# A change to a kernel

A Trainium2 kernel in raw Bass for eight cores. Each change is traced through the code before it is run; then its result is given, and at the end why.

## The inputs

From the reference program:

~~~python
D_MODEL = 1024
BATCH = 4
SEQ = 4096
DEPTH = 1
DN_HEADS = 4
DN_HEAD_K = 128
DN_HEAD_V = 128
DN_CONV = 4
DN_CHUNK = 64
DF_HEADS = 4
DF_HEAD = 64
DF_BLOCK = 128
ROPE_THETA = 500000.0
ROPE_DIM = DF_HEAD // 4
FFN_DIM = 2816
FFN_CONV = 3
EPS = 1e-6
POS_OFFSET_MAX = 1024
DN_QK = DN_HEADS * DN_HEAD_K
DN_V = DN_HEADS * DN_HEAD_V
DF_QK = 2 * DF_HEADS * DF_HEAD
DF_V = DF_HEADS * 2 * DF_HEAD
MIX_WIDTH = DN_V + DF_V
IN_SIZES = (DN_QK, DN_QK, DN_V, DN_V, DN_HEADS, DN_HEADS, DF_QK, DF_QK, DF_V)
IN_WIDTH = sum(IN_SIZES)
IN_SPLITS = tuple(sum(IN_SIZES[:i + 1]) for i in range(len(IN_SIZES) - 1))
def setup_inputs(seed: int = 0) -> dict:
    key = jax.random.key(seed)
    ks = jax.random.split(key, 24)
    f32 = jnp.float32
    L = DEPTH
    def nrm(k, shape, scale):
        return jax.random.normal(k, shape, f32) * scale
    def gain(k, n):
        return 1.0 + 0.02 * jax.random.normal(k, (L, n), f32)
    x = jax.random.normal(ks[0], (BATCH, SEQ, D_MODEL), f32)
    offset = jax.random.randint(ks[1], (BATCH, 1), 0, POS_OFFSET_MAX, dtype=jnp.int32)
    positions = offset + jnp.arange(SEQ, dtype=jnp.int32)[None, :]
    dt = jnp.exp(jax.random.uniform(ks[2], (L, DN_HEADS), f32, math.log(1e-3), math.log(1e-1)))
    dn_dt_bias = dt + jnp.log(-jnp.expm1(-dt))
    dn_a_log = jnp.log(jax.random.uniform(ks[3], (L, DN_HEADS), f32, 1.0, 16.0))
    return {
        'x': x,
        'positions': positions,
        'norm1_w': gain(ks[4], D_MODEL),
        'w_in': nrm(ks[5], (L, D_MODEL, IN_WIDTH), D_MODEL ** -0.5),
        'dn_conv_w': nrm(ks[6], (L, DN_CONV, 2 * DN_QK + DN_V), DN_CONV ** -0.5),
        'dn_a_log': dn_a_log,
        'dn_dt_bias': dn_dt_bias,
        'dn_norm_w': gain(ks[7], DN_HEAD_V),
        'df_q_norm_w': gain(ks[8], DF_HEAD),
        'df_k_norm_w': gain(ks[9], DF_HEAD),
        'df_lambda_q1': nrm(ks[10], (L, DF_HEAD), 0.1),
        'df_lambda_k1': nrm(ks[11], (L, DF_HEAD), 0.1),
        'df_lambda_q2': nrm(ks[12], (L, DF_HEAD), 0.1),
        'df_lambda_k2': nrm(ks[13], (L, DF_HEAD), 0.1),
        'df_subln_w': gain(ks[14], 2 * DF_HEAD),
        'w_out': nrm(ks[15], (L, MIX_WIDTH, D_MODEL), MIX_WIDTH ** -0.5),
        'norm2_w': gain(ks[16], D_MODEL),
        'w_up': nrm(ks[17], (L, D_MODEL, 2 * FFN_DIM), D_MODEL ** -0.5),
        'ffn_conv_w': nrm(ks[18], (L, FFN_CONV, 2 * FFN_DIM), FFN_CONV ** -0.5),
        'ffn_conv_b': nrm(ks[19], (L, 2 * FFN_DIM), 0.02),
        'w_down': nrm(ks[20], (L, FFN_DIM, D_MODEL), FFN_DIM ** -0.5),
    }
~~~

## The kernel

This version passes the check below. Parts that the changes do not touch are left out, as marked.

~~~python
import contextlib
import math
import numpy as np
import ml_dtypes
import concourse.bass as bass
import concourse.mybir as mybir
from concourse.bass_utils import run_bass_kernel_spmd
F32 = mybir.dt.float32
BF16 = mybir.dt.bfloat16
I32 = mybir.dt.int32
F32R = mybir.dt.float32r
ALU = mybir.AluOpType
# ... lines 13 to 15 left out
NB = 32
OB0 = 15
NOB = 17
D = 1024
# ... lines 20 to 24 left out
    def __init__(self, sem, events, step=1):
        self.sem = sem
        self.at = {}
# ... lines 28 to 33 left out
        self.pools = {p: [[0.0, ()] for _ in range(n)] for p, n in pools.items()}
    def step(self, key, engine, ns, rank, after=(), banks=(), table=None, late=100):
        self.steps[key] = (engine, ns, rank, after, banks, table, late)
    def run(self):
        self.order, self.engine, self.bank, self.freed, self.end = {}, {}, {}, {}, {}
        steps = self.steps
        left, follow = {}, {}
        for key, (engine, ns, rank, after, banks, table, late) in steps.items():
# ... lines 42 to 101 left out
def build_program():
# ... lines 103 to 111 left out
    nw_d = din("nw", [2, D], F32)
# ... lines 113 to 119 left out
    P, A, V, G, SP = nc.tensor, nc.scalar, nc.vector, nc.gpsimd, nc.sync
# ... lines 121 to 125 left out
    def sb(stack, name, shape, dt, side=None):
        return stack.enter_context(nc.sbuf_tensor(name, shape, dt, side=side))
    def bufs(stack, name, n, shape, dt):
        return [sb(stack, "%s_%d" % (name, i), shape, dt) for i in range(n)]
# ... lines 130 to 158 left out
    ph = contextlib.ExitStack()
# ... lines 160 to 168 left out
    xnT = sb(ph, "xnT", [128, 8 * 512], BF16)
# ... lines 170 to 182 left out
    MR = bufs(ph, "MR", 3, [128, 1024], F32R)
# ... lines 184 to 211 left out
    mixB = sb(rs_, "mixB", [128, NOB * 512], BF16, side="right")
    at = contextlib.ExitStack()
    qTd = sb(at, "qTd", [128, 4 * 2048], BF16)
    qTh = sb(at, "qTh", [128, 4 * 4], BF16)
    kTd = sb(at, "kTd", [128, 4 * 4096], BF16)
    Vd = sb(at, "Vd", [128, NB * 512], BF16)
# ... lines 218 to 225 stand in the diff
    turn_in = bufs(ph, "turn_in", 2, [128, 512], BF16)
    turn_out = bufs(ph, "turn_out", 2, [128, 512], BF16)
    u1 = sb(ph, "u1", [128, 512], F32)
# ... lines 229 to 232 left out
    df_v = banks(ph, "dfv", 2)
    ph.close()
    ph = contextlib.ExitStack()
# ... lines 236 to 243 stand in the diff
    rms = sb(ph, "rms", [128, 512], F32)
    osqd = sb(ph, "osqd", [128, 512], BF16)
# ... lines 246 to 249 left out
    FT = [(0, 384), (384, 384), (768, 384), (1152, 384), (1536, 384), (1920, 128)]
    NFT = len(FT)
    fh = contextlib.ExitStack()
    HT0 = 16
    HTW = HT0 + 2048
    hnT = sb(fh, "hnT", [128, 8 * HTW], BF16)
# ... lines 256 to 278 stand in the diff
    fh.close()
    def wup(pas, i, w, k):
# ... lines 281 to 308 left out
    plan = Plan({"proj": 2, "core": 6})
# ... lines 310 to 314 left out
        tt = b // 4
        at = b - 6.5
# ... lines 317 to 324 left out
    for tt in TTS:
        at = 4 * tt - 4.8
# ... lines 327 to 372 left out
    for tt in TTS:
        e = end_of_tile(tt)
        old = [(s_, e) for s_ in ("kd", "E1", "E2", "qd", "X", "Su")] if tt >= 2 else []
        at = 4 * tt - 2.9
# ... lines 377 to 381 left out
        tt = c // 4
        k_in = [("mu", tt, cc) for cc in KC]
        q_in = [("mu", tt, cc) for cc in QC]
        at = c - 2.6
# ... lines 386 to 421 left out
        at = c - 0.3
# ... lines 423 to 439 left out
    on = {e: tally("dn_" + e, plan.order[e]) for e in ("pe", "act", "dve", "pool")}
    wdn_in = {w: sem("wdn_in_" + w) for w in "gkvqz"}
    wdn_first = {}
    for tt in TTS:
# ... lines 444 to 448 left out
    def done(*key):
        t = on[plan.engine[key]]
        return t.sem, t.at[key]
# ... lines 452 to 454 left out
    NDF = len(df_items)
    df_last = {tt: n for n, (tt, cc) in enumerate(df_items)}
    df_first = {tt: min(n for n in range(NDF) if df_items[n][0] == tt) for tt in TTS}
    def df_cols(n):
        tt, cc = df_items[n]
        return 510 if tt == 3 and cc < 4 else 0
    def v_blocks(n):
        at = {}
        for tt in TTS:
# ... lines 464 to 467 left out
    NGR = NDF // 4
# ... lines 469 to 483 left out
    turn_put = [sem("turn_put%d" % i) for i in range(2)]
    halo_zero = sem("halo_zero")
    xs_out = sem("xs_out")
# ... lines 487 to 491 left out
    df_pe = tally("df_pe", ev)
    ev = []
    df_walk(lambda n: ev.append(("sqd", n)), lambda n: ev.extend([("ln", n), ("rs", n)]), lambda b: ev.append(("v", b)), lambda g: None)
    df_act = tally("df_act", ev)
# ... lines 496 to 498 left out
    df_dve = tally("df_dve", ev)
# ... lines 500 to 503 left out
        tt, cc = df_items[4 * g]
# ... lines 505 to 510 left out
        tt, cc = df_items[n]
# ... lines 512 to 517 left out
    groups = [None] + [(hp, 512 * gq, 16 + 4 * gq) for hp in range(4) for gq in range(4)]
    NG = len(groups)
    pairs = [(g, kb) for g in range(1, NG) for kb in range(groups[g][2] + 4)]
# ... lines 521 to 526 stand in the diff
        g, kb = pairs[p]
        return max(0, (kb - groups[g][2]) * 128)
    def at_walk(halo_score, score, halo_value, value, den, ms):
# ... lines 530 to 533 left out
        for t in range(NP + 11):
            if t + 3 < NP:
# ... lines 536 to 538 left out
            if 1 <= t <= NP:
# ... lines 540 to 547 left out
    at_pe = tally("at_pe", ev)
    uses = [e for e in ev if e[0] not in ("O", "hO")]
    use_n = {e: n for n, e in enumerate(uses)}
    at_act = tally("at_act", [a for e in uses for a in {"hS": [("hP",)], "S": [("P",) + e[1:]], "den": [("dl",) + e[1:], ("dr",) + e[1:]], "ms": [("ml",) + e[1:], ("mr",) + e[1:]]}[e[0]]])
# ... lines 552 to 566 left out
    at_dve = tally("at_dve", ev)
# ... lines 568 to 587 left out
    w2_in = sem("w2_in")
# ... lines 589 to 591 left out
    hT_in = [sem("hT_in%d" % i) for i in range(2)]
    o_act = tally("o_act", [e for ob in range(NOB + 1) for e in
                            ([(s, ob) for s in ("sq", "ln", "rs")] if ob < NOB else []) + ([("hnT", 0)] if ob == 2 else [])])
    o_dve = tally("o_dve", [e for ob in range(NOB + 1) for e in
# ... lines 596 to 603 left out
        for pas in range(2):
# ... lines 605 to 616 left out
    ff_downs = [(pas, ob) for pas in range(2) for ob in range(16)]
# ... lines 618 to 622 left out
    f_act = tally("f_act", [e for n, p in enumerate(ff_pairs + [None]) for e in
                            ([("ac0",) + p, ("ac1",) + p] if p else []) + ([("sg",) + ff_pairs[n - 1]] if n > 0 else [])])
    ev = []
    for n in range(len(ff_pairs) + 1):
        if n < len(ff_pairs):
            ev += [("c",) + ff_pairs[n] + (j, w) for j in (1, 0) for w in range(2)]
        if n > 0:
            pas, tt, i = ff_pairs[n - 1]
            ev.append(("act", pas, tt, i))
            if i == DEFER - 1 and n > DEFER:
                ev += [("res",) + e + (h,) for e in down_of(*((pas, tt - 1) if tt > 0 else (pas - 1, NFT - 1))) for h in range(2)]
    f_dve = tally("f_dve", ev + [("res",) + e + (h,) for e in down_of(1, NFT - 1) for h in range(2)])
    def last_down(pas, tt):
        return ("dn", pas, FT[tt][0] // 128 + FT[tt][1] // 128 - 1, 1)
# ... lines 637 to 642 stand in the diff
        return proj_ps[plan.bank[key][0]]
    def core_bank(*key, i=0):
        return core_ps[plan.bank[key][i]]
    def pe_bank_free(*key):
        for k in plan.freed[key]:
# ... lines 648 to 742 left out
    def pe_q(c, r):
        L, mr = Lt[c % 3], MR[c % 3]
# ... lines 745 to 836 left out
    PE_STEPS = {"cs": pe_cs, "xT": pe_xT, "gb": pe_gb, "pj": pe_pj, "vT": pe_vT, "nm": pe_nm, "fr": pe_fr, "ro": pe_ro, "kk": pe_kk, "mT": pe_mT, "q": pe_q,
                "r2": pe_r2, "eb": pe_eb, "qk": pe_qk, "W": pe_W, "V": pe_V, "S": pe_S, "O": pe_O, "on": pe_on}
    def pe_dn():
        for kind, *i in plan.order["pe"]:
            PE_STEPS[kind](*i)
    def pe_df_proj(n):
        tt, cc = df_items[n]
# ... lines 844 to 847 left out
            P.wait_ge(wdf_in["k"], 16 * 8)
        if cc == 0 and tt == 3:
# ... lines 850 to 855 stand in the diff
    def pe_df_norm(n):
        a0 = df_cols(n)
# ... lines 858 to 863 stand in the diff
        if b == 0:
# ... lines 865 to 870 stand in the diff
    def pe_df_turn(g):
        a0 = df_a0(g)
# ... lines 873 to 881 stand in the diff
                ins = P.matmul(ps[:, c:c + 4], lhsT=kTd[:, hp * 4096 + kb * 128:hp * 4096 + (kb + 1) * 128], rhs=qTh[:, hp * 4:hp * 4 + 4], start=(c == 0), stop=(c == 252))
        ins.then_inc(at_pe.sem, 1)
    def pe_score(p):
        g, kb = pairs[p]
        hp, q0, kd = groups[g]
        off = pair_off(p)
# ... lines 888 to 893 stand in the diff
        ins.then_inc(at_pe.sem, 1)
    def pe_halo_value():
        P.wait_ge(at_dve.sem, at_dve.at[("hm",)])
        for hp in range(4):
            for kb in range(16):
                ins = P.matmul(pO[:, hp * 4:hp * 4 + 4], lhsT=Vd[:, kb * 512 + hp * 128:kb * 512 + (hp + 1) * 128], rhs=hPT[:, kb * 16 + hp * 4:kb * 16 + hp * 4 + 4], start=(hp == 0 and kb == 0), stop=(hp == 3 and kb == 15))
        ins.then_inc(at_pe.sem, 1)
    def pe_value(p):
        g, kb = pairs[p]
        hp, q0, kd = groups[g]
        off = pair_off(p)
        if kb >= kd:
            P.wait_ge(at_dve.sem, at_dve.at["m", p])
        else:
            P.wait_ge(at_act.sem, at_act.at["P", p])
        if kb == 0:
            P.wait_ge(at_dve.sem, at_dve.at["raw", g - 1])
        for m in range(2):
            ins = P.matmul(pO[:, m * 512 + off:(m + 1) * 512], lhsT=Vd[:, kb * 512 + hp * 128:kb * 512 + (hp + 1) * 128], rhs=PT[p % NPT][:, m * 512 + off:(m + 1) * 512], start=(kb == 0), stop=(kb == kd + 3))
        ins.then_inc(at_pe.sem, 1)
    def pe_den(g):
        ps = slot(("den", g))
        P.wait_ge(at_act.sem, slot_free(("den", g)))
        if g == 0:
            P.wait_ge(at_dve.sem, at_dve.at[("hm",)])
            for kb in range(16):
                ins = P.matmul(ps[:, 0:16], lhsT=pval[:, :], rhs=hPT[:, kb * 16:(kb + 1) * 16], start=(kb == 0), stop=(kb == 15))
        else:
            P.wait_ge(at_dve.sem, at_dve.at["acc", g_last[g]])
# ... lines 923 to 926 left out
        ins.then_inc(at_pe.sem, 1)
    def pe_ms(g):
        n = 8 if g == 0 else 512
        P.wait_ge(at_act.sem, slot_free(("ms", g)))
        P.wait_ge(at_pool.sem, at_pool.at["sq", g])
        P.matmul(slot(("ms", g))[:, 0:n], lhsT=ones128, rhs=osqd[:, 0:n], start=True, stop=True).then_inc(at_pe.sem, 1)
    def pe_wo(ob):
        for half in range(2):
# ... lines 935 to 940 stand in the diff
            ins.then_inc(o_pe.sem, 1)
    def pe_hT():
        P.wait_ge(o_dve.sem, o_dve.at["hn", 0])
        for k in range(8):
            ins = P.transpose(out=wo_pb[0][:, k * 128:k * 128 + 2], in_=hn[0][rows(0), k * 128:(k + 1) * 128], identity=identb[rows(0), rows(0)])
        ins.then_inc(o_pe.sem, 1)
    def pe_ff_up(pas, tt, i):
        t0, N = FT[tt]
# ... lines 949 to 954 stand in the diff
            for w in range(2):
                P.wait_ge(f_dve.sem, f_dve.at[("c",) + ff_pairs[n - 3] + (0, w)])
        for w in range(2):
            ps = up_ps[(2 * n + w) % 6]
            for k in range(8):
                ins = P.matmul(ps[:, 0:N + 2], lhsT=wup(pas, i, w, k), rhs=hnT[:, k * HTW + HT0 - 2 + t0:k * HTW + HT0 + t0 + N], start=(k == 0), stop=(k == 7))
            ins.then_inc(f_pe.sem, 1)
    def pe_ff_down(pas, tt):
# ... lines 963 to 965 left out
        for ob, j in ff_blocks(tt):
            for half in range(2):
                if (pas, ob) != (0, 0):
                    P.wait_ge(f_dve.sem, f_dve.at["res", *ff_downs[ff_dn[pas, ob] - 1], half])
                for i in range(11):
                    ins = P.matmul(dn_ps2[half][:, :], lhsT=actT[(pas * NFT + tt) % 2][i][:, j * 128:(j + 1) * 128], rhs=Wd[:, i * 1024 + half * 512:i * 1024 + (half + 1) * 512], start=(i == 0), stop=(i == 10))
                ins.then_inc(f_pe.sem, 1)
# ... lines 973 to 991 stand in the diff
            A.wait_ge(*done("xT", b - 2))
        if b >= 4:
            A.wait_ge(*done("xn", b - 4))
        signal(A.activation(out=xn[b % 2][:], in_=xt[b % 3][:], func=AF.Square, accum_out=ss[b % 4][:, 0:1]), "sq", b)
    def act_xln(b):
        A.wait_ge(*done("sq", b))
        signal(A.activation(out=ss[b % 4][:, 1:2], in_=ss[b % 4][:, 0:1], func=AF.Ln, bias=EPS, scale=1.0 / D), "xln", b)
    def act_xrs(b):
        A.wait_ge(*done("xln", b))
        signal(A.activation(out=ss[b % 4][:, 2:3], in_=ss[b % 4][:, 1:2], func=AF.Exp, scale=-0.5), "xrs", b)
    def act_xnT(b):
        tt, j = b // 4, b % 4
        A.wait_ge(*done("xT", b))
        if j == 0 and tt > 0:
            A.wait_ge(xs_out, 16 * tt)
            A.wait_ge(*done("gb", tt - 1))
            A.wait_ge(*done("pj", tt - 1, tile_chains(tt - 1)[-1]))
        signal(A.activation(out=xnT3[:, :, j * 128:(j + 1) * 128], in_=as_bf(proj_bank("xT", b)).rearrange("p (k t) -> p k t", k=8), func=AF.Copy), "xnT", b)
# ... lines 1010 to 1012 left out
        signal(A.activation(out=s_[:, 16:32], in_=s_[:, 0:16], func=AF.Exp), "ge1", tt)
# ... lines 1014 to 1016 left out
        signal(A.activation(out=s_[:, 32:48], in_=s_[:, 16:32], func=AF.Ln, bias=1.0), "gsp", tt)
# ... lines 1018 to 1020 left out
        signal(A.activation(out=small[tt % 2][:, 48:64].rearrange("p (j c) -> p j c", c=4), in_=ps3[:, :, 4:8], func=AF.Exp, scale=-1.0), "ge2", tt)
# ... lines 1022 to 1024 left out
        signal(A.activation(out=s_[:, 64:80], in_=s_[:, 48:64], func=AF.Ln, bias=1.0), "gbl", tt)
    def act_gbt(tt):
        A.wait_ge(*done("gbl", tt))
        signal(A.activation(out=bbuf[:, tt * 16:tt * 16 + 16], in_=small[tt % 2][:, 64:80], func=AF.Exp, scale=-1.0), "gbt", tt)
# ... lines 1029 to 1034 left out
        signal(A.activation(out=d3, in_=proj_bank("pj", tt, cc)[:, c0:512].rearrange("p (b t) -> p b t", t=128), func=AF.Silu), "zs", tt, cc)
# ... lines 1036 to 1043 left out
        signal(A.activation(out=stg[n % 3][:, p0 + 3:515], in_=proj_bank("pj", tt, cc)[:, p0:512], func=AF.Copy), "st", tt, cc)
# ... lines 1045 to 1061 left out
        signal(A.activation(out=rsb[m % 3][:, c0:512], in_=proj_bank("nm", tt, cc)[:, c0:512], func=AF.Ln, bias=EPS, scale=1.0), "ln", tt, cc)
# ... lines 1063 to 1082 left out
        signal(A.activation(out=sc[tt % 2][:, 0:64], in_=core_bank("cs", tt)[:, 0:64], func=AF.Exp), "sx", tt)
# ... lines 1084 to 1086 left out
        signal(A.activation(out=sc[tt % 2][:, 80:112], in_=core_bank("cs", tt)[:, 48:80], func=AF.Copy), "sy", tt)
# ... lines 1088 to 1099 left out
    def half(bank, s):
# ... lines 1101 to 1105 left out
        signal(A.activation(out=m_of(c), in_=heads(core_bank("mT", c)[:, :]), func=AF.Copy), "M0", c)
# ... lines 1107 to 1109 left out
        signal(A.activation(out=m_of(c), in_=heads(core_bank("q", c, 0)[:, :]), func=AF.Copy), "me", c)
    def act_ma(c, r):
        A.wait_ge(*done("q", c, r))
        signal(A.activation(out=m_of(c)[:, 0:2, :], in_=half(core_bank("q", c, r), 0), func=AF.Copy), "ma", c, r)
# ... lines 1114 to 1116 left out
        signal(A.activation(out=m_of(c)[:, 2:4, :], in_=half(core_bank("q", c, r, i=1), 0), func=AF.Copy), "mb", c, r)
    def act_le(c, r):
        A.wait_ge(*done("q", c, r))
        signal(A.activation(out=Lt[c % 3][:], in_=core_bank("q", c, r, i=2 if r < 5 else 1)[:, :], func=AF.Copy), "le", c, r)
# ... lines 1121 to 1134 left out
        signal(A.activation(out=vn[c % 2][:], in_=core_bank("V", c)[:, :], func=AF.Copy), "vn", c)
# ... lines 1136 to 1141 left out
        signal(A.activation(out=Sbf[c % 2][:], in_=S32[:], func=AF.Copy), "Sb", c)
# ... lines 1143 to 1146 left out
        signal(A.activation(out=osq[:], in_=core_bank("O", c)[:, :], func=AF.Square), "o2", c)
# ... lines 1148 to 1151 left out
        signal(A.activation(out=rsO[:], in_=core_bank("on", c)[:, :], func=AF.Ln, bias=EPS, scale=1.0), "ol", c)
    def act_or(c):
        A.wait_ge(*done("ol", c))
        signal(A.activation(out=rsO[:], in_=rsO[:], func=AF.Exp, scale=-0.5), "or", c)
# ... lines 1156 to 1164 left out
        A.wait_ge(rp_dve.sem, rp_dve.at["sb"])
        A.activation(out=rtab, in_=rfrac, func=AF.Sin, scale=6.2831).then_inc(rp_act, 1)
    def act_df_proj(n):
        a0 = df_cols(n)
        A.wait_ge(df_pe.sem, df_pe.at["proj", n])
        A.activation(out=sqd[n % 2][:, a0:512], in_=df_ps[n % 4][:, a0:512], func=AF.Square).then_inc(df_act.sem, 1)
    def act_df_norm(n):
        a0 = df_cols(n)
        A.wait_ge(df_pe.sem, df_pe.at["pn", n])
        if n >= 2:
            A.wait_ge(df_dve.sem, df_dve.at["qn", n - 2])
        A.activation(out=rsd[n % 2][:, a0:512], in_=dn_nrm[0][:, a0:512], func=AF.Ln, bias=EPS, scale=1.0).then_inc(df_act.sem, 1)
        A.wait_ge(df_act.sem, df_act.at["ln", n])
        A.activation(out=rsd[n % 2][:, a0:512], in_=rsd[n % 2][:, a0:512], func=AF.Exp, scale=-0.5).then_inc(df_act.sem, 1)
    def act_df_values(b):
        A.wait_ge(df_pe.sem, df_pe.at["v", b])
        A.activation(out=Vd[:, b * 512:(b + 1) * 512], in_=df_v[b % 2][:, :], func=AF.Copy).then_inc(df_act.sem, 1)
    def act_halo():
        A.wait_ge(at_pe.sem, at_pe.at[("hS",)])
        A.activation(out=hPT[:], in_=slot(("hS",))[:, 0:256], func=AF.Exp, scale=0.125).then_inc(at_act.sem, 1)
    def act_exp(p):
        off = pair_off(p)
        A.wait_ge(at_pe.sem, at_pe.at["S", p])
        if p >= NPT:
            A.wait_ge(at_pe.sem, at_pe.at["O", p - NPT])
            A.wait_ge(at_dve.sem, at_dve.at["acc", p - NPT])
        if off == 0:
            A.activation(out=PT[p % NPT][:], in_=slot(("S", p))[:], func=AF.Exp, scale=0.125).then_inc(at_act.sem, 1)
        else:
            A.activation(out=both(PT[p % NPT])[:, :, off:512], in_=both(slot(("S", p)))[:, :, off:512], func=AF.Exp, scale=0.125).then_inc(at_act.sem, 1)
    def act_den(g):
# ... lines 1196 to 1201 stand in the diff
    def act_ms(g):
        n = 8 if g == 0 else 512
        A.wait_ge(at_pe.sem, at_pe.at["ms", g])
        A.activation(out=rms[:, 0:n], in_=slot(("ms", g))[:, 0:n], func=AF.Ln, bias=EPS, scale=1.0).then_inc(at_act.sem, 1)
        A.wait_ge(at_act.sem, at_act.at["ml", g])
        A.activation(out=rms[:, 0:n], in_=rms[:, 0:n], func=AF.Exp, scale=-0.5).then_inc(at_act.sem, 1)
    def act_hn(ob):
        s_ = hss[ob % 3]
        A.wait_ge(o_dve.sem, o_dve.at["res", ob, 1])
        if ob > 0:
            A.wait_ge(o_act.sem, o_act.at["sq", ob - 1])
        if ob >= 3:
            A.wait_ge(o_dve.sem, o_dve.at["hn", ob - 3])
        r = rows(ob)
        A.activation(out=hsq[r, :], in_=hr[ob % 3][r, :], func=AF.Square, accum_out=s_[r, 0:1]).then_inc(o_act.sem, 1)
        A.wait_ge(o_act.sem, o_act.at["sq", ob])
        A.activation(out=s_[r, 1:2], in_=s_[r, 0:1], func=AF.Ln, bias=EPS, scale=1.0 / D).then_inc(o_act.sem, 1)
        A.wait_ge(o_act.sem, o_act.at["ln", ob])
        A.activation(out=s_[r, 2:3], in_=s_[r, 1:2], func=AF.Exp, scale=-0.5).then_inc(o_act.sem, 1)
    def act_hnT():
        A.wait_ge(o_pe.sem, o_pe.at["hT", 0])
        A.activation(out=hnT3[:, :, HT0 - 2:HT0], in_=wo_pb[0][:, :].rearrange("p (k t) -> p k t", k=8)[:, :, 0:2], func=AF.Copy).then_inc(o_act.sem, 1)
    def act_ff_up(pas, tt, i):
        t0, N = FT[tt]
        n = ff_n[pas, tt, i]
        for w in range(2):
# ... lines 1228 to 1230 left out
            if n >= 3:
                old = ff_pairs[n - 3]
                if w == 0:
                    A.wait_ge(f_act.sem, f_act.at[("sg",) + old])
                A.wait_ge(f_dve.sem, f_dve.at[("act",) + old])
            A.activation(out=uacc[n % 3][w][:, 0:N], in_=up_ps[(2 * n + w) % 6][:, 2:N + 2], func=AF.Identity, scale=pp[:, wc + 2:wc + 3], bias=pp[:, 204 + c:205 + c]).then_inc(f_act.sem, 1)
    def act_ff_gate(pas, tt, i):
        n = ff_n[pas, tt, i]
        N = FT[tt][1]
# ... lines 1240 to 1242 left out
        A.activation(out=sgt[n % 2][:, 0:N], in_=uacc[n % 3][0][:, 0:N], func=AF.Silu).then_inc(f_act.sem, 1)
    def act_program():
        A.wait_ge(pp_in, 16)
        A.activation(out=misc[:, 0:4], in_=pp[:, 248:252], func=AF.Exp).then_inc(setup.sem, 1)
# ... lines 1247 to 1269 stand in the diff
        V.wait_ge(*done("xrs", b))
        if b >= 2:
            V.wait_ge(*done("xT", b - 2))
        signal(V.scalar_tensor_tensor(out=xn[b % 2][:], in0=xt[b % 3][:], scalar=ss[b % 4][:, 2:3], in1=w1r[:], op0=ALU.mult, op1=ALU.mult), "xn", b)
# ... lines 1274 to 1280 left out
        signal(V.tensor_tensor(out=small[tt % 2][:, 0:16].rearrange("p (j c) -> p j c", c=4), in0=ps3[:, :, 0:4], in1=pp[:, 252:256].unsqueeze(1).broadcast_to([128, 4, 4]), op=ALU.add), "dt", tt)
    def dve_g(tt):
        V.wait_ge(*done("gsp", tt))
        signal(V.tensor_tensor(out=gbuf[:, tt * 16:tt * 16 + 16].rearrange("p (j c) -> p j c", c=4), in0=small[tt % 2][:, 32:48].rearrange("p (j c) -> p j c", c=4), in1=misc[:, 0:4].unsqueeze(1).broadcast_to([128, 4, 4]), op=ALU.mult), "g", tt)
    def dve_lb(tt):
        V.wait_ge(*done("gbl", tt))
        signal(V.tensor_scalar(out=lbuf[:, tt * 16:tt * 16 + 16], in0=small[tt % 2][:, 64:80], scalar1=-1.0, scalar2=None, op0=ALU.mult), "lb", tt)
    def dve_tap(j, tt, cc):
        n = conv_n[tt, cc]
        c0 = first_col(tt, cc)
        sg, ac = stg[n % 3], acc[n % 6]
# ... lines 1292 to 1310 left out
        signal(V.tensor_tensor(out=d3, in0=as_bf(proj_bank("vT", tt, cc))[:, 0:512].rearrange("p (j t) -> p j t", j=4), in1=each(b4), op=ALU.mult), "vt", tt, cc)
# ... lines 1312 to 1315 left out
        signal(V.tensor_scalar(out=sc[tt % 2][:, 64:80], in0=sc[tt % 2][:, 48:64], scalar1=-1.0, scalar2=None, op0=ALU.mult), "nb", tt)
# ... lines 1317 to 1321 left out
        signal(V.tensor_tensor(out=heads(kdec[c % 3][:]), in0=heads(as_bf(core_bank("fr", c))[:, 0:512]), in1=each(scale(c, "behind", 0, 4)), op=ALU.mult), "kd", c)
# ... lines 1323 to 1439 left out
    def dve_acc(p):
        g, kb = pairs[p]
# ... lines 1442 to 1499 left out
    def dve_ff_up(pas, tt, i):
        n = ff_n[pas, tt, i]
        N = FT[tt][1]
        for j in (1, 0):
            for w in range(2):
# ... lines 1505 to 1509 left out
                V.scalar_tensor_tensor(out=uacc[n % 3][w][:, 0:N], in0=up_ps[(2 * n + w) % 6][:, j:j + N], scalar=pp[:, wc + j:wc + j + 1], in1=uacc[n % 3][w][:, 0:N], op0=ALU.mult, op1=ALU.add).then_inc(f_dve.sem, 1)
    def dve_ff_act(pas, tt, i):
        n = ff_n[pas, tt, i]
        N = FT[tt][1]
        V.wait_ge(f_act.sem, f_act.at["sg", pas, tt, i])
# ... lines 1515 to 1518 left out
        V.tensor_tensor(out=actT[(pas * NFT + tt) % 2][i][:, 0:N], in0=uacc[n % 3][1][:, 0:N], in1=sgt[n % 2][:, 0:N], op=ALU.mult).then_inc(f_dve.sem, 1)
    def dve_ff_down(pas, tt):
        for ob, j in ff_blocks(tt):
            n = ff_dn[pas, ob]
            V.wait_ge(h_in[n % 3], 16 * (n // 3 + 1))
            for half in range(2):
                hf = slice(half * 512, (half + 1) * 512)
                V.wait_ge(f_pe.sem, f_pe.at["dn", pas, ob, half])
                V.tensor_tensor(out=hts[n % 3][:, hf], in0=dn_ps2[half][:, :], in1=hts[n % 3][:, hf], op=ALU.add).then_inc(f_dve.sem, 1)
    def dve_program():
# ... lines 1529 to 1538 left out
        V.wait_ge(setup.sem, setup.at["expl"])
        V.scalar_tensor_tensor(out=misc[:, 4:5], in0=misc[:, 6:7], scalar=-LAM_INIT, in1=misc[:, 5:6], op0=ALU.add, op1=ALU.subtract).then_inc(setup.sem, 1)
        V.wait_ge(const_in, 48)
# ... lines 1542 to 1560 stand in the diff
            if n > 0:
                pas, tt, i = ff_pairs[n - 1]
                dve_ff_act(pas, tt, i)
# ... lines 1564 to 1570 stand in the diff
            G.wait_ge(*done("t3", *convs[n - 3]))
            G.wait_ge(*done("ho", *convs[n - 3]))
        if tt > 0:
# ... lines 1574 to 1590 left out
    def pool_mu(tt, cc):
# ... lines 1592 to 1594 left out
        if tt >= 2:
            G.wait_ge(*done("S", end_of_tile(tt)))
            if own(end_of_tile(tt)):
                G.wait_ge(*done("O", end_of_tile(tt)))
# ... lines 1599 to 1636 left out
    def pool_df_tables(tt):
        if tt == 0:
            G.wait_ge(rope_out, 16)
        if tt >= 2:
            G.wait_ge(df_dve.sem, df_dve.at["add", df_last[tt - 2] // 4])
        for t, tab in enumerate((Stab, Ctab)):
# ... lines 1643 to 1650 stand in the diff
    def pool_wup(dst, pair0, n, pas, done):
        for k in range(8):
            for w in range(2):
# ... lines 1654 to 1656 left out
    def pool_wd(pas):
        for i in range(11):
            G.dma_start(out=Wd[:, i * 1024:(i + 1) * 1024], in_=w_down[pas * 1408 + i * 128:pas * 1408 + (i + 1) * 128, :]).then_inc(wd_in, 16)
    def pool_sq(g):
        G.wait_ge(at_dve.sem, at_dve.at["oc", g])
        G.tensor_tensor(out=of_one(osqd, g), in0=of_map(raw, g, 0), in1=of_map(raw, g, 0), op=ALU.mult).then_inc(at_pool.sem, 1)
    def pool_program():
        G.memset(halo[:], 0.0).then_inc(pool_setup, 1)
        G.memset(S32[:], 0.0).then_inc(pool_setup, 1)
        G.memset(Sbf[1][:], 0.0).then_inc(pool_setup, 1)
        for w in "gkv":
# ... lines 1668 to 1693 stand in the diff
            SP.wait_ge(h_out[n % 3], 16 * (n // 3))
        if pas == 1:
            SP.wait_ge(h_out[ff_dn[0, ob] % 3], 16 * (ff_dn[0, ob] // 3 + 1))
        SP.dma_start(out=hts[n % 3][:], in_=out_d[ob * 128:(ob + 1) * 128, :]).then_inc(h_in[n % 3], 16)
    def sp_ff_store(n):
        pas, ob = ff_downs[n]
        SP.wait_ge(f_dve.sem, f_dve.at["res", pas, ob, 1])
        SP.dma_start(out=out_d[ob * 128:(ob + 1) * 128, :], in_=hts[n % 3][:]).then_inc(h_out[n % 3], 16)
    def sp_load(b):
        if b >= 3:
            SP.wait_ge(*done("xn", b - 3))
        SP.dma_start(out=xt[b % 3][:], in_=xl[b * 128:(b + 1) * 128, :]).then_inc(x_in[b % 3], 16)
    def sp_keep(tt):
        SP.wait_ge(*done("xnT", 4 * tt + 3))
        SP.dma_start(out=xs_d[tt], in_=xnT[:]).then_inc(xs_out, 16)
    def sp_hT(ob):
        SP.wait_ge(o_dve.sem, o_dve.at["hn", ob])
        SP.dma_start(out=hnT3[:, :, HT0 + (ob - 1) * 128:HT0 + ob * 128], in_=hn[ob % 2][:], transpose=True).then_inc(hT_in[ob % 2], 16)
    def sp_keep_h(ob):
        SP.wait_ge(o_dve.sem, o_dve.at["res", ob, 1])
        SP.dma_start(out=out_d[(ob - 1) * 128:ob * 128, :], in_=hr[ob % 3][:]).then_inc(hr_out[ob % 3], 16)
    def sp_turn_get(g):
        SP.wait_ge(df_dve.sem, max([df_dve.at["qn", 4 * g + 3]] + ([df_dve.at["add", g - 2]] if g >= 2 else [])))
        for m in range(2):
            SP.dma_start(out=turn_in[g % 2][64 * m:64 * m + 64, df_a0(g):512], in_=df_rows(g, m)).then_inc(turn_get[g % 2], 16)
    def sp_turn_put(g):
        SP.wait_ge(df_dve.sem, df_dve.at["add", g])
        for m in range(2):
            dst = qTh[64 * m:64 * m + 16, :].rearrange("p (h m t) -> p h m t", m=2, t=2)[:, :, m, :] if g == HALO else df_rows(g, m)
            SP.dma_start(out=dst, in_=turn_out[g % 2][64 * m:64 * m + 64, df_a0(g):512]).then_inc(turn_put[g % 2], 16)
    def sp_program():
        sp_load(0)
        SP.dma_start(out=pp[:], in_=pp_d[:, :]).then_inc(pp_in, 16)
        SP.dma_start(out=w1r[:], in_=nw_d[0:1, :].partition_broadcast(128)).then_inc(w1_in, 16)
        SP.dma_start(out=cb[:], in_=cb_d[:, :]).then_inc(const_in, 16)
        sp_load(1)
        sp_load(2)
        SP.dma_start(out=cf[:], in_=cf_d[:, :]).then_inc(const_in, 16)
        SP.dma_start(out=pval[:], in_=pval_d[:, :]).then_inc(const_in, 16)
        SP.dma_start(out=posr, in_=posr_d[:, :]).then_inc(pos_in, 16)
        for kind, *i in plan.order["sp"]:
            if kind == "xl" and i[0] >= 3:
                sp_load(*i)
            elif kind == "xs":
                sp_keep(*i)
            if (kind, *i) == ("xs", 1):
# ... lines 1740 to 1746 stand in the diff
                sp_turn_put(g - 1)
# ... lines 1748 to 1757 stand in the diff
            SP.dma_start(out=xr[ob % 3][rows(ob), :], in_=xl[t0:(OB0 + ob + 1) * 128, :]).then_inc(xr_in[ob % 3], 16)
            if ob >= 3:
                sp_keep_h(ob - 2)
                sp_hT(ob - 2)
# ... lines 1762 to 1773 stand in the diff
            sp_ff_store(n)
            if n + 3 < ND:
# ... lines 1776 to 1782 stand in the diff
    pool_program()
    sp_program()
# ... lines 1785 to 1829 left out
def make_in_maps(inp):
# ... lines 1831 to 1841 left out
    for c in range(8):
        b, half = c // 2, c % 2
# ... lines 1844 to 1858 left out
def kernel(**inputs):
# ... lines 1860 to 1864 left out
    res = run_bass_kernel_spmd(nc, maps, core_ids=list(range(8)))
    out = np.zeros((4, 4096, D), np.float32)
    for c in range(8):
        b, half = c // 2, c % 2
        out[b, half * 2048:(half + 1) * 2048] = res.results[c]["out"]
    return out
~~~

## The check

Each version is built for the chip and then run in the instruction-level simulator with its race detector on. The run must end, and the outputs must be finite and agree with the reference within bounds. A version can fail by a data race, a semaphore race, a deadlock, NaN or inf, wrong values, a read of memory that it has not written, or a refusal by the build. The simulator fills memory that was never written with NaN and refuses most reads of bytes that still belong to an earlier tile.

## Change 1, to the kernel above

~~~diff
--- before.py
+++ after.py
@@ -218,8 +218,7 @@
     ph = contextlib.ExitStack()
     Wdf = wbuf
     xs = [wbuf[:, 12288:16384], sb(ph, "xs_s", [128, 4096], BF16)]
-    Stab = bufs(ph, "Stab", 2, [128, 512], F32)
-    Ctab = bufs(ph, "Ctab", 2, [128, 512], F32)
+    Stab, Ctab = zip(*[(sb(ph, "Stab_%d" % i, [128, 512], F32), sb(ph, "Ctab_%d" % i, [128, 512], F32)) for i in range(2)])
     sqd = bufs(ph, "sqd", 2, [128, 512], BF16)
     rsd = bufs(ph, "rsd", 2, [128, 512], F32)
     qh = sb(ph, "qh", [128, 8], BF16)
@@ -236,8 +235,8 @@
     Wo = sb(rs_, "Wo", [128, 8 * 1024], BF16, side="right")
     NPT = 5
     PT = bufs(ph, "PT", NPT, [128, 1024], BF16)
+    hPT = sb(ph, "hPT", [128, 256], BF16)
     raw = sb(ph, "raw", [128, 1024], F32)
-    hPT = sb(ph, "hPT", [128, 256], BF16)
     PaccP = bufs(ph, "PaP", 2, [128, 1024], BF16)
     PaccO = bufs(ph, "PaO", 2, [128, 1024], BF16)
     rec = sb(ph, "rec", [128, 1024], F32)
@@ -256,23 +255,23 @@
     hnT3 = hnT[:, :].rearrange("p (k t) -> p k t", k=8)
     hts = bufs(fh, "ht", 3, [128, D], F32)
     wup0b = sb(fh, "wup0b", [128, 2 * 2048], BF16)
-    Wd = sb(fh, "Wd", [128, 11 * 1024], BF16)
+    hss = bufs(fh, "hss", 3, [128, 4], F32)
     ph = contextlib.ExitStack()
     w2r = sb(ph, "w2r", [128, D], F32)
     xr = bufs(ph, "xr", 3, [128, D], F32)
     hr = hts
     hsq = sb(ph, "hsq", [128, D], BF16)
     hn = bufs(ph, "hn", 2, [128, D], BF16)
-    hss = bufs(ph, "hss", 3, [128, 4], F32)
     wo_ps = banks(ph, "wops", 6)
     wo_pb = banks(ph, "wopb", 1, BF16)
     ph.close()
+    Wd = sb(fh, "Wd", [128, 11 * 1024], BF16)
+    uacc = [bufs(fh, "uacc%d" % a, 2, [128, 384], F32) for a in range(3)]
+    sgt = bufs(fh, "sg", 2, [128, 384], F32)
+    actT = [bufs(fh, "act%d" % a, 11, [128, 384], BF16) for a in range(2)]
     rs_.close()
     ph = contextlib.ExitStack()
     wup1 = sb(ph, "wup1", [128, 11 * 2048], BF16)
-    uacc = [bufs(ph, "uacc%d" % a, 2, [128, 384], F32) for a in range(3)]
-    sgt = bufs(ph, "sg", 2, [128, 384], F32)
-    actT = [bufs(ph, "act%d" % a, 11, [128, 384], BF16) for a in range(2)]
     up_ps = banks(ph, "upps", 6)
     dn_ps2 = banks(ph, "downps", 2)
     ph.close()
@@ -521,6 +520,7 @@
     NP = len(pairs)
     g_last = {g: n for n, (g, kb) in enumerate(pairs)}
     g_last[0] = -1
+    first_of_7 = min(p for p, (g, kb) in enumerate(pairs) if kb >= 28 or groups[g][1] >= 1536)
     den_step = {g_last[g] + 3: g for g in range(NG)}
     ms_step = {g_last[g] + 11: g for g in range(NG)}
     def pair_off(p):
@@ -637,6 +637,18 @@
     def phase_end(E, n):
         E.drain().then_inc(phase, 1)
         E.wait_ge(phase, 5 * n)
+    def dn_bank_free(i):
+        for k in (plan.pools["proj"][i] if i < 2 else plan.pools["core"][i - 2])[1]:
+            P.wait_ge(*done(*k))
+    def turned(g):
+        return [(turn_put[i], 32 * len([k for k in range(g + 1) if k % 2 == i])) for i in range(2)]
+    LAST_V = ("O", NP - 1)
+    LAST_G = NG - 1
+    def mix_ready(ob):
+        return 0 if ob == 0 else max(g for g in range(1, NG) if groups[g][1] // 512 == (ob - 1) // 4)
+    def hn_blocks(tt):
+        return (FT[tt][0] + FT[tt][1]) // 128
+    LAST_ON = {r: max(ob for ob in range(NOB) if ob % 3 == r) for r in range(3)}
     def hs(h):
         return slice(h * 128, (h + 1) * 128)
     def proj_bank(*key):
@@ -850,6 +862,8 @@
             P.wait_ge(wdf_in["q"], 16 * 8)
         if n >= 4:
             P.wait_ge(df_dve.sem, df_dve.at["qn", n - 4])
+        else:
+            dn_bank_free(n)
         for k in range(8):
             ins = P.matmul(df_ps[n % 4][:, a0:512], lhsT=Wdf[:, k * 1536 + cc * 128:k * 1536 + cc * 128 + 128], rhs=xs[tt % 2][:, k * 512 + a0:(k + 1) * 512], start=(k == 0), stop=(k == 7))
         ins.then_inc(df_pe.sem, 1)
@@ -858,6 +872,8 @@
         P.wait_ge(df_act.sem, df_act.at["sqd", n])
         if n >= 1:
             P.wait_ge(df_act.sem, df_act.at["ln", n - 1])
+        else:
+            dn_bank_free(4)
         P.matmul(dn_nrm[0][:, a0:512], lhsT=blk64, rhs=sqd[n % 2][:, a0:512], start=True, stop=True).then_inc(df_pe.sem, 1)
     def pe_df_values(b):
         tt, j = b // 4, b % 4
@@ -865,6 +881,8 @@
             P.wait_ge(wdf_in["v"], 16 * 8)
         if b >= 2:
             P.wait_ge(df_act.sem, df_act.at["v", b - 2])
+        else:
+            dn_bank_free(6 + b)
         for k in range(8):
             ins = P.matmul(df_v[b % 2][:, :], lhsT=xs[tt % 2][:, k * 512 + j * 128:k * 512 + (j + 1) * 128], rhs=Wdf[:, k * 1536 + 1024:k * 1536 + 1536], start=(k == 0), stop=(k == 7))
         ins.then_inc(df_pe.sem, 1)
@@ -873,9 +891,14 @@
         P.wait_ge(turn_get[g % 2], 32 * (g // 2 + 1))
         if g >= 1:
             P.wait_ge(df_dve.sem, df_dve.at["u1", g - 1])
+        else:
+            dn_bank_free(5)
         P.matmul(df_rot[0][:, a0:512], lhsT=rotT, rhs=turn_in[g % 2][:, a0:512], start=True, stop=True).then_inc(df_pe.sem, 1)
     def pe_halo_score():
         ps = slot(("hS",))
+        for sm, v in turned(df_last[6] // 4):
+            P.wait_ge(sm, v)
+        P.wait_ge(df_dve.sem, df_dve.at["qn", NDF - 1])
         for kb in range(16):
             for hp in range(4):
                 c = kb * 16 + hp * 4
@@ -888,6 +911,13 @@
         ps = slot(("S", p))
         if use_n["S", p] >= 3:
             P.wait_ge(at_act.sem, slot_free(("S", p)))
+        elif p == 0:
+            P.wait_ge(df_dve.sem, df_dve.at["u1", NGR - 1])
+        else:
+            P.wait_ge(df_act.sem, df_act.at["v", NB - 1])
+        if p == first_of_7:
+            for sm, v in turned(NGR - 1):
+                P.wait_ge(sm, v)
         for m in range(2):
             lo, hi = 64 * m, 64 * m + 64
             ins = P.matmul(ps[:, m * 512 + off:(m + 1) * 512], lhsT=kTd[lo:hi, hp * 4096 + kb * 128:hp * 4096 + (kb + 1) * 128], rhs=qTd[lo:hi, hp * 2048 + q0 + off:hp * 2048 + q0 + 512], start=True, stop=True)
@@ -935,6 +965,12 @@
             n = 2 * ob + half
             if n >= 6:
                 P.wait_ge(o_dve.sem, o_dve.at["res", (n - 6) // 2, n % 2])
+            elif n < 2:
+                P.wait_ge(at_dve.sem, at_dve.at["raw", LAST_G])
+            else:
+                P.wait_ge(at_act.sem, at_act.at["mr", LAST_G])
+            if half == 0:
+                P.wait_ge(at_dve.sem, at_dve.at["mix", mix_ready(ob)])
             for m in range(8):
                 mix = mixA if m < 4 else mixB
                 ins = P.matmul(wo_ps[n % 6][rows(ob), :], lhsT=mix[:, (ob * 4 + m % 4) * 128 + (126 if ob == 0 else 0):(ob * 4 + m % 4 + 1) * 128], rhs=Wo[:, m * 1024 + half * 512:m * 1024 + (half + 1) * 512], start=(m == 0), stop=(m == 7))
@@ -949,6 +985,16 @@
         n = ff_n[pas, tt, i]
         if (tt, i) == (0, 0):
             P.wait_ge(wup_in[pas], 16 * 16)
+        if pas == 0 and i == 0:
+            b = hn_blocks(tt)
+            if tt == 0:
+                P.wait_ge(o_act.sem, o_act.at["hnT", 0])
+            for r in range(2):
+                P.wait_ge(hT_in[r], 16 * len([ob for ob in range(1, b + 1) if ob % 2 == r]))
+        if n < 3:
+            for w in range(2):
+                last = max(u for u in range(2 * NOB) if u % 6 == 2 * n + w)
+                P.wait_ge(o_dve.sem, o_dve.at["res", last // 2, last % 2])
         if (pas, tt, i) == (0, 0, 9):
             P.wait_ge(wup0b_in, 16 * 16)
         if n >= 3:
@@ -973,19 +1019,15 @@
     def pe_program():
         P.wait_ge(const_in, 48)
         pe_dn()
-        phase_end(P, 1)
         df_walk(pe_df_proj, pe_df_norm, pe_df_values, pe_df_turn)
-        phase_end(P, 2)
         at_walk(pe_halo_score, pe_score, pe_halo_value, pe_value, pe_den, pe_ms)
-        phase_end(P, 3)
         P.wait_ge(wo_in, 16 * 8)
         for ob in range(NOB):
             pe_wo(ob)
             if ob == 2:
                 pe_hT()
-        phase_end(P, 4)
         ff_walk(pe_ff_up, pe_ff_down)
-        phase_end(P, 5)
+        phase_end(P, 1)
     def act_sq(b):
         A.wait_ge(x_in[b % 3], 16 * (b // 3 + 1))
         if b >= 2:
@@ -1196,6 +1238,9 @@
         A.wait_ge(at_pe.sem, at_pe.at["den", g])
         if g > 0:
             A.wait_ge(at_dve.sem, at_dve.at["o", g - 1])
+        else:
+            for sm, v in turned(NGR - 1):
+                A.wait_ge(sm, v)
         A.activation(out=of_group(rec, g), in_=of_group(slot(("den", g)), g), func=AF.Ln, bias=1e-30, scale=1.0).then_inc(at_act.sem, 1)
         A.wait_ge(at_act.sem, at_act.at["dl", g])
         A.activation(out=of_group(rec, g), in_=of_group(rec, g), func=AF.Exp, scale=-1.0).then_inc(at_act.sem, 1)
@@ -1247,23 +1292,20 @@
         A.wait_ge(setup.sem, setup.at["s2"])
         A.activation(out=misc[:, 5:7], in_=misc[:, 5:7], func=AF.Exp).then_inc(setup.sem, 1)
         act_dn()
-        phase_end(A, 1)
+        A.wait_ge(xs_out, 16 * 8)
         df_walk(act_df_proj, act_df_norm, act_df_values, lambda g: None)
-        phase_end(A, 2)
         at_walk(act_halo, act_exp, lambda: None, lambda p: None, act_den, act_ms)
-        phase_end(A, 3)
         for ob in range(NOB + 1):
             if ob < NOB:
                 act_hn(ob)
             if ob == 2:
                 act_hnT()
-        phase_end(A, 4)
         act_ff_up(*ff_pairs[0])
         for n in range(1, len(ff_pairs)):
             act_ff_up(*ff_pairs[n])
             act_ff_gate(*ff_pairs[n - 1])
         act_ff_gate(*ff_pairs[-1])
-        phase_end(A, 5)
+        phase_end(A, 1)
     def dve_xn(b):
         if b == 0:
             V.wait_ge(w1_in, 16)
@@ -1542,19 +1584,16 @@
         V.tensor_copy(out=onesr[:], in_=ones128).then_inc(setup.sem, 1)
         V.tensor_scalar(out=misc[:, 7:8], in0=pp[:, 67:68], scalar1=1.0 - LAM_INIT, scalar2=None, op0=ALU.mult).then_inc(setup.sem, 1)
         dve_dn()
-        phase_end(V, 1)
+        V.wait_ge(xs_out, 16 * 8)
         df_walk(lambda n: None, dve_df_norm, lambda b: None, dve_df_turn)
-        phase_end(V, 2)
         V.wait_ge(setup.sem, setup.at["subln"])
         dve_at_walk(dve_halo_mask, dve_acc, dve_raw, dve_o, dve_close)
-        phase_end(V, 3)
         V.wait_ge(w2_in, 16)
         dve_res(0)
         for ob in range(1, NOB):
             dve_res(ob)
             dve_hn(ob - 1)
         dve_hn(NOB - 1)
-        phase_end(V, 4)
         for n in range(len(ff_pairs) + 1):
             if n < len(ff_pairs):
                 dve_ff_up(*ff_pairs[n])
@@ -1564,7 +1603,7 @@
                 if i == DEFER - 1 and n > DEFER:
                     dve_ff_down(*((pas, tt - 1) if tt > 0 else (pas - 1, NFT - 1)))
         dve_ff_down(1, NFT - 1)
-        phase_end(V, 5)
+        phase_end(V, 1)
     def pool_hi(tt, cc):
         n = conv_n[tt, cc]
         if n >= 3:
@@ -1643,8 +1682,7 @@
             r0 = t * 64 + tt * 8
             G.dma_start(out=tab[tt % 2][:], in_=rope_d[4 * r0:4 * r0 + 32, :].unsqueeze(0).broadcast_to([4, 32, 512])).then_inc(tab_in[tt % 2], 16)
     def pool_df_x(tt):
-        if tt == 0:
-            G.wait_ge(xs_out, 16)
+        G.wait_ge(xs_out, 16 * (tt + 1))
         if tt >= 2:
             G.wait_ge(df_pe.sem, max(df_pe.at["proj", df_last[tt - 2]], df_pe.at["v", 4 * (tt - 2) + 3]))
         G.dma_start(out=xs[tt % 2][:], in_=xs_d[tt]).then_inc(xs_in[tt % 2], 16)
@@ -1668,26 +1706,28 @@
             for k in range(8):
                 pool_wdn(w, k)
         pool_dn()
-        phase_end(G, 1)
         G.memset(qTh[:], 0.0).then_inc(halo_zero, 1)
         pool_df_tables(0)
         for tt in TTS[1:]:
             pool_df_x(tt)
             pool_df_tables(tt)
-        phase_end(G, 2)
+        G.wait_ge(df_pe.sem, max(df_pe.at["v", NB - 1], df_pe.at["proj", NDF - 1]))
         for k in range(8):
             G.dma_start(out=Wo[:, k * 1024:(k + 1) * 1024], in_=w_out[k * 128:(k + 1) * 128, :]).then_inc(wo_in, 16)
         pool_wup(wbuf, 0, 9, 0, wup_in[0])
         for g in range(NG):
             pool_sq(g)
-        phase_end(G, 3)
+        G.wait_ge(o_dve.sem, o_dve.at["res", NOB - 8, 1])
         pool_wup(wup0b, 9, 2, 0, wup0b_in)
+        for ob in range(NOB - 3, NOB):
+            G.wait_ge(o_dve.sem, o_dve.at["hn", ob])
+        for r in range(2):
+            G.wait_ge(hT_in[r], 16 * 8)
         pool_wd(0)
-        phase_end(G, 4)
         pool_wup(wup1, 0, 11, 1, wup_in[1])
         G.wait_ge(f_pe.sem, f_pe.at[last_down(0, NFT - 1)])
         pool_wd(1)
-        phase_end(G, 5)
+        phase_end(G, 1)
     def sp_ff_load(n):
         pas, ob = ff_downs[n]
         if n >= 3:
@@ -1740,7 +1780,6 @@
                 SP.wait_ge(rp_act, 1)
                 SP.dma_start(out=rope_d[:, :].rearrange("(r h) t -> r h t", h=4), in_=rtab.unsqueeze(1).broadcast_to([128, 4, 512])).then_inc(rope_out, 16)
         SP.wait_ge(xs_out, 16 * 8)
-        phase_end(SP, 1)
         for g in range(NGR):
             sp_turn_get(g)
             if g >= 1:
@@ -1748,10 +1787,10 @@
         sp_turn_put(NGR - 1)
         for i in range(2):
             SP.wait_ge(turn_put[i], 32 * len([g for g in range(NGR) if g % 2 == i]))
-        phase_end(SP, 2)
-        phase_end(SP, 3)
-        SP.dma_start(out=w2r[:], in_=nw_d[1:2, :].partition_broadcast(128)).then_inc(w2_in, 16)
+        SP.wait_ge(at_pe.sem, at_pe.at[LAST_V])
         for ob in OBS:
+            if ob == 2:
+                SP.dma_start(out=w2r[:], in_=nw_d[1:2, :].partition_broadcast(128)).then_inc(w2_in, 16)
             if ob >= 3:
                 SP.wait_ge(o_dve.sem, o_dve.at["res", ob - 3, 1])
             t0 = OB0 * 128 + 126 if ob == 0 else (OB0 + ob) * 128
@@ -1762,12 +1801,9 @@
         for ob in (NOB - 2, NOB - 1):
             sp_keep_h(ob)
             sp_hT(ob)
-        for r in range(2):
-            SP.wait_ge(hT_in[r], 16 * 8)
-        phase_end(SP, 4)
+        ND = len(ff_downs)
         for r in range(3):
             SP.wait_ge(hr_out[r], 16 * len([ob for ob in range(1, NOB) if ob % 3 == r]))
-        ND = len(ff_downs)
         for n in range(3):
             sp_ff_load(n)
         for n in range(ND):
@@ -1776,7 +1812,7 @@
                 sp_ff_load(n + 3)
         for r in range(3):
             SP.wait_ge(h_out[r], 16 * len([n for n in range(ND) if n % 3 == r]))
-        phase_end(SP, 5)
+        phase_end(SP, 1)
     pe_program()
     act_program()
     dve_program()
~~~

### Trace

1. The hunks, in the diff's order.
 - `Stab`/`Ctab` become interleaved: Stab_0, Ctab_0, Stab_1, Ctab_1.
 - `hPT` moves ahead of `raw`.
 - `hss` joins `fh`. `Wd`, already in `fh`, moves after the `ph` that holds w2r, xr, hsq, hn closes, and `uacc`, `sgt`, `actT` move into `fh` behind it.
 - New names: `first_of_7`, `dn_bank_free`, `turned`, `LAST_V`, `LAST_G`, `mix_ready`, `hn_blocks`, `LAST_ON`.
 - PE gains waits in proj, norm, values, turn, halo score, score, wo and ff_up.
 - `act_den(0)` waits on `turned(NGR - 1)`.
 - Phase barriers 1 to 4 go on all five engines. ACT and DVE gain `xs_out` 128.
 - Pool's `pool_df_x` waits `16 * (tt + 1)`; Pool gains waits before Wo, wup0b and Wd.
 - SP gains `LAST_V`, loads w2r at ob 2, and loses the hT_in waits.

2. Last barrier. `phase_end(E, 1)` increments `phase` once per engine and waits for 5. Each of the five engines calls it once, so it is reachable.

3. DeltaNet to projection, PSUM. Proj n < 4 uses banks 0 to 3 through `dn_bank_free(n)`, norm bank 4, turn bank 5, values 6 and 7. `proj` has 2 and `core` 6, so index i maps to proj[i] or core[i - 2]. Each call waits for the recorded freeing steps of that bank. The filling of that list is left out; its initial shape `[0.0, ()]` and `plan.freed` fit the use.

4. DeltaNet to projection, SBUF. Do ACT and DVE overwrite live bytes? Proj 0 sits after all `pe_dn` work on PE, and the Trainium skill (the TensorE page) states matmuls complete in program order. ACT squares only after proj 0, so PE's old reads are over. The xnT store is covered by `xs_out` 128. Pool's memset of `qTh` and its writes to `xs_s` and the tables start right after `pool_dn`. Which old buffers lie there, and what Pool's last old step waits for, are in left-out lines; this stays open.

5. `xs_out` counts. `act_xnT` waits `16 * tt` before overwriting xnT, so store tt - 1 lands before store tt is issued. The wait 16 * (tt + 1) therefore identifies its store. tt = 1 needs 32, tt = 7 needs 128, eight stores in all.

6. Bytes of the attention stack against the projection stack, same base. Projection: xs_s 0..8192, Stab_0 ..10240, Ctab_0 ..12288, Stab_1 ..14336, Ctab_1 ..16384, sqd ..18432, rsd ..22528, qh, turn_in from 22560, turn_out from 24608, u1 from 26656. Attention: PT 0..10240, hPT ..10752, raw ..14848, PaP ..18944, PaO ..23040, rec ..27136, then rms, osqd.

7. Can PT or hPT hit a table still read? PT[0..3] cover xs_s; its readers are earlier PE matmuls. PT[4] covers Stab_0, hPT covers Ctab_0: even tiles, last tile 6. tt 0..2 give one group, tt 3..7 two, so NGR = 13 and df_last[6] // 4 = 10. `turned(10)` waits 192 on turn_put[0], 160 on turn_put[1]. Each put follows `add`, so the table reads of group 10 are over before hS, thus before hPT.

8. Could group 11's puts meet the 160 meant for group 9? `turn_out[1]` is rewritten by `add` 11 before put 11. The guard for that rewrite is in left-out DVE lines, and the buffer reuse needs it; the printed code shows no contrary path.

9. raw, PaP, PaO cover the rest of Ctab_0, Stab_1, Ctab_1, sqd, rsd, qh and part of turn_in_0. The DVE accumulation waits for `P`, behind PE's waits on the last `qn` and `u1`, and `turned(12)` in `act_den(0)` reaches DVE through `dr` before Stab_1 or Ctab_1 is written; sqd's PE read precedes `ln`, which precedes `qn`.

10. Operands of scores. Groups of hp 0 have 20, 24, 28 pairs, so `first_of_7` is 72, the first pair at q0 1536. Tiles up to 6 came through `turned(10)` and `qn` NDF - 1; tile 7 through `turned(12)`. Later pairs follow on the same queue.

11. Banks into attention. wo's waits (`raw` for n < 2, `mr` after) match pO in banks 0, 1 and slots in 2 to 7. hS takes banks 2, 3, freed by the last `qn`. Score 0 takes 4, 5: norm's last `ln` precedes that `qn`, and `u1` 12 frees rot. Score 1 takes 6, 7, freed by `v` 31. That also completes Vd for value matmuls.

12. Wo and wbuf. Pool waits for the last `v` and `proj`, so Wdf and xs[0] are dead. Wo stood beside an attention stack about as tall as the projection stack; the exact sum needs left-out constants.

13. Output projection. `mix_ready(1)` = 13 (hp 3, gq 0), `mix_ready(16)` = 16, `mix_ready(0)` = 0. In `fh`: hnT 33024 B, hts 12288, wup0b 8192, hss three of 16 B, each starting at a multiple of 32, then w2r at 53600, xr, hsq, hn ending 76128. Vd spans 49184..81952. SP's xr load waits `("O", NP - 1)`, so Vd is dead. hnT and hts lie over qTd and kTd, whose scores ended earlier.

14. Can w2r at ob 2 lock up DVE, which waits `w2_in` first? OBS is defined out of sight; if its first three trips are 0, 1, 2, no trip before that load waits on `res`. No cycle.

15. Wd. Its 22528 B equal w2r 4096 + xr 12288 + hsq 2048 + hn 4096 exactly, so uacc starts at 76128, beyond every live wo buffer. Pool waits `hn` up to 16 and hT_in 128 twice before `pool_wd(0)`: 16 transposes, 8 per parity. wup0b waits `res` 9. wup1 may reach mixB and Wo, but `hn` 16 implies all wo matmuls ended.

16. FFN start. Tile 0 has 3 blocks: hT_in[0] 16, hT_in[1] 32, plus the ACT halo copy. Buffer hn[1] is reused at ob 5, so transpose 3 must land first. up_ps banks 0..5 wait for u = 30, 31, 32, 33, 28, 29. The wo_pb bank is read by `hnT` 0, on which PE waits.

17. hts handover. `sp_ff_load(0..2)` has no printed wait for n < 3. SP earlier waited `hn` 16 in `sp_hT(16)`, which ends DVE reads, and the ACT squares behind them. The hr_out waits end the stores and make `out_d` valid.

18. Space. `fh` totals about 105312 B, plus wbuf 36992 and right side about 51200 if mixA stands there: about 193 KB, below about 212,800, with constants unseen.

19. Weighing. Every replaced barrier after the projection phase is closed by a printed wait. The riskiest printed access is ACT writing hPT over Ctab_0, closed by `for sm, v in turned(df_last[6] // 4)`. The residual risk is Pool's early writes after `pool_dn` over unseen DeltaNet buffers, a data race if a late reader lies there. The forecast is a pass.

Verdict before the run: it passes the check (chance of passing: 66 in 100).

### Result

The version passed the check.

## Why change 1 passed

A near version failed with a data race:

~~~text
RaceCondition: Single-core race (core 0)
WRITE(kTd) without proper synchronization with prior op READ(xnT) that updates xs_out to 128, but this WRITE only waited on xs_out >= 112. The prior op is SDMA packets on HWDGE queue of SP (qSPDynamicHW) engines 0,1,2,3,4,5,6,7,8,9,10,11,12,13,14,15 (#46 on engine 0).
Prior Instruction I-29621 :  SP DMACopy out=[dt.bfloat16@xs_set+3670016:[[4096, 128], [1, 4096]]] in=[dt.bfloat16@xnT_set:[[4096, 128], [1, 4096]]] queue=qSPDynamicHW mode=Copy oob_is_err=True cce_op=AluOpType.bypass single_packet=False ant_dge_precooked=True  update:S[xs_out]+=16
[cut]
~~~

From that version to this one:

~~~diff
--- before.py
+++ after.py
@@ -1293,4 +1293,5 @@
         A.activation(out=misc[:, 5:7], in_=misc[:, 5:7], func=AF.Exp).then_inc(setup.sem, 1)
         act_dn()
+        A.wait_ge(xs_out, 16 * 8)
         df_walk(act_df_proj, act_df_norm, act_df_values, lambda g: None)
         at_walk(act_halo, act_exp, lambda: None, lambda p: None, act_den, act_ms)
@@ -1584,4 +1585,5 @@
         V.tensor_scalar(out=misc[:, 7:8], in0=pp[:, 67:68], scalar1=1.0 - LAM_INIT, scalar2=None, op0=ALU.mult).then_inc(setup.sem, 1)
         dve_dn()
+        V.wait_ge(xs_out, 16 * 8)
         df_walk(lambda n: None, dve_df_norm, lambda b: None, dve_df_turn)
         V.wait_ge(setup.sem, setup.at["subln"])
@@ -1681,6 +1683,5 @@
             G.dma_start(out=tab[tt % 2][:], in_=rope_d[4 * r0:4 * r0 + 32, :].unsqueeze(0).broadcast_to([4, 32, 512])).then_inc(tab_in[tt % 2], 16)
     def pool_df_x(tt):
-        if tt == 0:
-            G.wait_ge(xs_out, 16)
+        G.wait_ge(xs_out, 16 * (tt + 1))
         if tt >= 2:
             G.wait_ge(df_pe.sem, max(df_pe.at["proj", df_last[tt - 2]], df_pe.at["v", 4 * (tt - 2) + 3]))
~~~

The change removes the barrier between the DeltaNet part and the differential projection, so buffers of the second part may be written while the SP stores of `xnT` to `xs_d` still read the first part's memory. The place that breaks in the near version is a write of `kTd` over bytes that the last store still reads.

The near version shows it. Its message pairs a WRITE(kTd) with the SP DMACopy that reads `xnT` and raises `xs_out` to 128, while the writer had only waited for 112. The stores add 16 each, so 112 is seven stores, and the eighth could still be reading. 112 is what `act_xnT` waits at tt = 7 (`16 * tt`). That the writer is a DVE instruction is likely; the printed part of the message does not name it.

This version puts `A.wait_ge(xs_out, 16 * 8)` and `V.wait_ge(xs_out, 16 * 8)` ahead of `df_walk`. In `pool_df_x` each load waits `16 * (tt + 1)`, so tile tt is read from DRAM only after its own store landed. In the earlier kernel `SP.wait_ge(xs_out, 16 * 8)` before `phase_end(SP, 1)` gave every engine this order. The rule comes from the message; the DMA page agrees that only a full completion count shows the transfer done.

The trace in hindsight. The forecast was right. Step 4 decided it, with "the xnT store is covered by `xs_out` 128", and step 5 counted the stores correctly: eight, the last reaching 128. Step 4 did not name `kTd` as the buffer over `xnT`. Steps 3, 8, 12 and 14 rested in part on left-out lines (bank bookkeeping, the DVE guard, the space constants, the order of OBS), and step 4 left open Pool's early writes. The pass settles those doubts for the simulator, including the space doubt of steps 12 and 18; nothing about a chip was run.

To carry over. When an all-engine barrier is removed, list the DMA stores still reading the old buffers and check that each engine that writes the overlapping new ones waits, itself or through the signal of an engine that has waited, for the last store's full count, not the count of the store before it.
